# Restaged state-space chunk pipeline beside the projection pairs, with split decay scratch in DRAM and rebalanced SBUF buffer counts

A Trainium2 kernel in Tile, reviewed for correctness before it was run.

## The reference

~~~python
import jax, jax.numpy as jnp
from jax import lax
import numpy as np
D_MODEL = 1024
BATCH = 1
SEQ = 1024
DEPTH = 1
D_CONV = D_MODEL
CONV_A_WIDTH = 3
EXPAND = 2
D_INNER = EXPAND * D_MODEL
HEAD_DIM = 64
N_HEADS = D_INNER // HEAD_DIM
N_GROUPS = 4
D_STATE = 128
SSD_CONV_WIDTH = 4
CHUNK = 128
D_XBC = D_INNER + 2 * N_GROUPS * D_STATE
D_FF = 2816
FFN_CONV_WIDTH = 3
N_IN = 2 * D_MODEL + 3 * D_CONV + D_INNER + D_XBC + N_HEADS
EPS = 1e-5
DT_MIN = 1e-3
DT_MAX = 1e-1
kernel_name = "hybrid_shortconv_ssd_gated_merge_convffn"
def rmsnorm(x, w):
    xf = x.astype(jnp.float32)
    y = xf * lax.rsqrt(jnp.mean(xf * xf, axis=-1, keepdims=True) + EPS)
    return (y * w.astype(jnp.float32)).astype(x.dtype)
def causal_dwconv(x, w):
    k, c = w.shape
    return lax.conv_general_dilated(
        x, w[:, None, :].astype(x.dtype), window_strides=(1,), padding=[(k - 1, 0)],
        dimension_numbers=("NWC", "WIO", "NWC"), feature_group_count=c)
def ssd_chunked_scan(xh, dt, a, bmat, cmat):
    b, s, h, p = xh.shape
    g, n = bmat.shape[-2:]
    j = h // g
    c = s // CHUNK
    x_ = (xh.astype(jnp.float32) * dt[..., None]).reshape(b, c, CHUNK, g, j, p)
    log_a = jnp.moveaxis((dt * a).reshape(b, c, CHUNK, g, j), 2, -1)
    bc = bmat.astype(jnp.float32).reshape(b, c, CHUNK, g, n)
    cc = cmat.astype(jnp.float32).reshape(b, c, CHUNK, g, n)
    a_cum = jnp.cumsum(log_a, axis=-1)
    causal = jnp.tril(jnp.ones((CHUNK, CHUNK), dtype=bool))
    seg = a_cum[..., :, None] - a_cum[..., None, :]
    decay_in = jnp.exp(jnp.where(causal, seg, -jnp.inf))
    cb = jnp.einsum("bclgn,bcsgn->bcgls", cc, bc)
    y_diag = jnp.einsum("bcgjls,bcsgjp->bclgjp", cb[:, :, :, None] * decay_in, x_)
    decay_to_end = jnp.exp(a_cum[..., -1:] - a_cum)
    states = jnp.einsum("bclgn,bcgjl,bclgjp->bcgjpn", bc, decay_to_end, x_)
    chunk_decay = jnp.exp(a_cum[..., -1])
    def step(carry, inp):
        st, dec = inp
        return carry * dec[..., None, None] + st, carry
    init = jnp.zeros((b, g, j, p, n), jnp.float32)
    _, prev = lax.scan(step, init, (jnp.moveaxis(states, 1, 0), jnp.moveaxis(chunk_decay, 1, 0)))
    prev = jnp.moveaxis(prev, 0, 1)
    y_off = jnp.einsum("bclgn,bcgjpn,bcgjl->bclgjp", cc, prev, jnp.exp(a_cum))
    return (y_diag + y_off).reshape(b, s, h, p)
def gated_group_rmsnorm(y, z, w):
    bsz, s, d = y.shape
    yf = (y.astype(jnp.float32) * jax.nn.silu(z.astype(jnp.float32))).reshape(bsz, s, N_GROUPS, d // N_GROUPS)
    yf = yf * lax.rsqrt(jnp.mean(yf * yf, axis=-1, keepdims=True) + EPS)
    return (yf.reshape(bsz, s, d) * w.astype(jnp.float32)).astype(y.dtype)
def hybrid_mixer(u, w_in, conv_a_w, w_a_out, ssd_conv_w, ssd_conv_b, dt_bias, a_log,
                 d_skip, ssd_norm_w, w_s_out, w_o):
    bsz, s, _ = u.shape
    proj = u @ w_in
    sizes = [D_MODEL, D_MODEL, D_CONV, D_CONV, D_CONV, D_INNER, D_XBC, N_HEADS]
    offsets = np.cumsum(sizes)[:-1].tolist()
    gate_a, gate_s, b_a, c_a, v_a, z, xbc, dt_raw = jnp.split(proj, offsets, axis=-1)
    y_a = (b_a * causal_dwconv(c_a * v_a, conv_a_w)) @ w_a_out
    xbc = jax.nn.silu(causal_dwconv(xbc, ssd_conv_w) + ssd_conv_b)
    xs, bs, cs = jnp.split(xbc, [D_INNER, D_INNER + N_GROUPS * D_STATE], axis=-1)
    xh = xs.reshape(bsz, s, N_HEADS, HEAD_DIM)
    dt = jax.nn.softplus(dt_raw.astype(jnp.float32) + dt_bias.astype(jnp.float32))
    a = -jnp.exp(a_log.astype(jnp.float32))
    y = ssd_chunked_scan(xh, dt, a,
                         bs.reshape(bsz, s, N_GROUPS, D_STATE),
                         cs.reshape(bsz, s, N_GROUPS, D_STATE))
    y = y + d_skip.astype(jnp.float32)[:, None] * xh.astype(jnp.float32)
    y = y.reshape(bsz, s, D_INNER).astype(u.dtype)
    y_s = gated_group_rmsnorm(y, z, ssd_norm_w) @ w_s_out
    merged = jax.nn.sigmoid(gate_a) * y_a + jax.nn.sigmoid(gate_s) * y_s
    return merged @ w_o
def conv_gated_mlp(v, w_up, ffn_conv_w, ffn_conv_b, w_down):
    hv = v @ w_up
    h1, h3 = jnp.split(hv, 2, axis=-1)
    h1 = causal_dwconv(h1, ffn_conv_w) + ffn_conv_b
    return (jax.nn.silu(h1) * h3) @ w_down
def setup_inputs(seed: int = 0) -> dict:
    key = jax.random.key(seed)
    ks = jax.random.split(key, 24)
    f32 = jnp.float32
    def nrm(k, shape, scale):
        return jax.random.normal(k, shape, f32) * scale
    dt0 = jnp.exp(jax.random.uniform(ks[9], (DEPTH, N_HEADS), f32)
                  * (np.log(DT_MAX) - np.log(DT_MIN)) + np.log(DT_MIN))
    dt_bias = dt0 + jnp.log(-jnp.expm1(-dt0))
    return {
        "x": nrm(ks[0], (BATCH, SEQ, D_MODEL), 1.0),
        "norm_mix_w": 1.0 + nrm(ks[1], (DEPTH, D_MODEL), 0.02),
        "w_in": nrm(ks[2], (DEPTH, D_MODEL, N_IN), D_MODEL ** -0.5),
        "conv_a_w": nrm(ks[3], (DEPTH, CONV_A_WIDTH, D_CONV), CONV_A_WIDTH ** -0.5),
        "w_a_out": nrm(ks[4], (DEPTH, D_CONV, D_MODEL), D_CONV ** -0.5),
        "ssd_conv_w": nrm(ks[5], (DEPTH, SSD_CONV_WIDTH, D_XBC), SSD_CONV_WIDTH ** -0.5),
        "ssd_conv_b": nrm(ks[6], (DEPTH, D_XBC), 0.02),
        "dt_bias": dt_bias,
        "a_log": jnp.log(jax.random.uniform(ks[7], (DEPTH, N_HEADS), f32, 1.0, 16.0)),
        "d_skip": 1.0 + nrm(ks[8], (DEPTH, N_HEADS), 0.02),
        "ssd_norm_w": 1.0 + nrm(ks[10], (DEPTH, D_INNER), 0.02),
        "w_s_out": nrm(ks[11], (DEPTH, D_INNER, D_MODEL), D_INNER ** -0.5),
        "w_o": nrm(ks[12], (DEPTH, D_MODEL, D_MODEL), D_MODEL ** -0.5),
        "norm_ffn_w": 1.0 + nrm(ks[13], (DEPTH, D_MODEL), 0.02),
        "w_up": nrm(ks[14], (DEPTH, D_MODEL, 2 * D_FF), D_MODEL ** -0.5),
        "ffn_conv_w": nrm(ks[15], (DEPTH, FFN_CONV_WIDTH, D_FF), FFN_CONV_WIDTH ** -0.5),
        "ffn_conv_b": nrm(ks[16], (DEPTH, D_FF), 0.02),
        "w_down": nrm(ks[17], (DEPTH, D_FF, D_MODEL), D_FF ** -0.5),
        "final_norm_w": 1.0 + nrm(ks[18], (D_MODEL,), 0.02),
    }
def reference(x, norm_mix_w, w_in, conv_a_w, w_a_out, ssd_conv_w, ssd_conv_b, dt_bias,
              a_log, d_skip, ssd_norm_w, w_s_out, w_o, norm_ffn_w, w_up, ffn_conv_w,
              ffn_conv_b, w_down, final_norm_w):
    h = x
    for l in range(DEPTH):
        u = rmsnorm(h, norm_mix_w[l])
        h = h + hybrid_mixer(u, w_in[l], conv_a_w[l], w_a_out[l], ssd_conv_w[l], ssd_conv_b[l],
                             dt_bias[l], a_log[l], d_skip[l], ssd_norm_w[l], w_s_out[l], w_o[l])
        v = rmsnorm(h, norm_ffn_w[l])
        h = h + conv_gated_mlp(v, w_up[l], ffn_conv_w[l], ffn_conv_b[l], w_down[l])
    return rmsnorm(h, final_norm_w)
_drawn_inputs = setup_inputs
def setup_inputs(seed=0):
    import zlib
    import numpy as np
    out = dict(_drawn_inputs(seed))
    spreads = {}
    factors = {'ssd_conv_b': 4.161,
     'd_skip': 8.0,
     'ssd_norm_w': 5.981,
     'norm_ffn_w': 4.302,
     'ffn_conv_b': 6.617,
     'final_norm_w': 2.902}
    for name, (base, spread) in spreads.items():
        noise = np.random.default_rng([zlib.crc32(name.encode()), seed]).standard_normal(out[name].shape)
        drawn = base * np.exp(spread * noise) if base else spread * noise
        out[name] = __import__('jax').numpy.asarray(drawn.astype(out[name].dtype))
    for name, factor in factors.items():
        out[name] = (out[name] * factor).astype(out[name].dtype)
    return out
~~~

## The kernel before

This version passed the check below.

Parts that the change does not touch are left out, as marked.

~~~python
from contextlib import ExitStack
import concourse.bass as bass
import concourse.tile as tile
from concourse import mybir
from concourse._compat import with_exitstack
from concourse.masks import make_identity
F32 = mybir.dt.float32
F32R = mybir.dt.float32r
AF = mybir.ActivationFunctionType
ALU = mybir.AluOpType
PSUM = bass.MemoryType.PSUM
DRAM = bass.MemoryType.DRAM
P = 128
SEQ = 1024
DM = 1024
HALF = 512
NK = DM // P
NG = 4
NH = 32
HG = NH // NG
HD = 64
DFF = 2816
NFF = DFF // P
KF = NFF // 2
NCH = SEQ // P
EPS = 1e-5
GA, GS, BA, CA, VA, ZZ, XB, BB, CB = 0, 8, 16, 24, 32, 40, 56, 72, 76
NIN = 80 * P
NRAW, NW, NWX, NBIG, NB4, NC2, NT2, NROW = 4, 11, 4, 14, 3, 6, 3, 6
LO_DVE = ("t1", "b22")
NWAT = 1
BEFORE = (
    ("xb", 16), ("z", 0), ("xb", 18), ("z", 2), ("xb", 20), ("xb", 22), ("xb", 0), ("xb", 2),
)
BESIDE = (
    ("xb", 4), ("z", 4), ("xb", 6), ("z", 6), ("ca", 0), ("ca", 1), ("ba", 0),
    ("xb", 8), ("z", 8), ("xb", 10), ("z", 10), ("ca", 2), ("ca", 3), ("ba", 2),
    ("xb", 12), ("z", 12), ("xb", 14), ("z", 14), ("ca", 4), ("ca", 5), ("ba", 4),
    ("ca", 6), ("ca", 7), ("ba", 6), ("gs", 0), ("gs", 2), ("gs", 4), ("gs", 6), ("ga", 6),
)
D0, DSTEP = 11, 6
LOADS, DECAY, TRANS, NORM = -8, -6, -4, 3
AHEAD = 300
LATE, LATE4, FIN4 = 2, 4, 2
def f32(ap):
    return ap.bitcast(F32)
@with_exitstack
def tile_block(
    ctx: ExitStack,
    tc: tile.TileContext,
    x: bass.AP,
    norm_mix_w: bass.AP,
    w_in: bass.AP,
    w_dt: bass.AP,
    conv_a_w: bass.AP,
    w_a_out: bass.AP,
    ssd_conv_w: bass.AP,
    ssd_conv_b: bass.AP,
    dt_bias: bass.AP,
    a_log: bass.AP,
    d_skip: bass.AP,
    ssd_norm_w: bass.AP,
    w_s_out: bass.AP,
    w_o: bass.AP,
    norm_ffn_w: bass.AP,
    w_up: bass.AP,
    ffn_conv_w: bass.AP,
    ffn_conv_b: bass.AP,
    w_down: bass.AP,
    final_norm_w: bass.AP,
    out: bass.AP,
):
    nc = tc.nc
    pe, dve, act, pool, sp = nc.tensor, nc.vector, nc.scalar, nc.gpsimd, nc.sync
    def mkpool(name, bufs, **kw):
        return ctx.enter_context(tc.tile_pool(name=name, bufs=bufs, **kw))
    cst = mkpool("cst", 1)
    wp = mkpool("wp", 1)
    big = mkpool("big", 1)
    scr = mkpool("scr", 1)
    dram = mkpool("dram", 1, space=DRAM)
    psm = mkpool("psm", 4, space=PSUM)
    mixer = ctx.enter_context(ExitStack())
    scm = mixer.enter_context(tc.tile_pool(name="scm", bufs=1))
    cur = {"b4": scm, "n": NB4}
    def big_tile(name, dt=F32, shape=(P, 4, HALF)):
        return big.tile(list(shape), dt, tag="big", name=name, bufs=NBIG)
    def s4(name):
        return scr.tile([P, SEQ + 4], F32, tag="s4", name=name, bufs=3)
    def b4(name, shape=(P, SEQ)):
        return cur["b4"].tile(list(shape), F32, tag="b4", name=name, bufs=cur["n"])
    def extra_tile(name, dt=F32, shape=(P, 4, HALF)):
        return cur["x"].tile(list(shape), dt, tag="x", name=name, bufs=4)
    def c2(name, dt=F32):
        return scr.tile([P, HALF], dt, tag="c2", name=name, bufs=NC2)
    def t2(name):
        return scr.tile([P, HALF], F32, tag="t2", name=name, bufs=NT2)
    def w2(name, tag="w", dt=F32R):
        return wp.tile([P, HALF], dt, tag=tag, name=name, bufs=NW if tag == "w" else NWX)
    def row(name, w=2 * P):
        return cur["row"].tile([P, w], F32, tag="row", name=name, bufs=NROW)
    def tiny(name, w=1):
        return scr.tile([P, w], F32, tag="tiny", name=name, bufs=12)
    def mm_tile(name):
        return psm.tile([P, HALF], F32, tag="mm", name=name)
    def sd_tile(name):
        return psm.tile([P, HALF], F32, tag="sd", name=name)
    def const(shape, name, src=None):
        t = cst.tile(shape, F32, name=name)
# ... lines 110 to 112 left out
    def split(v, hi, lo, eng=None):
        act.copy(hi, v)
        (eng or pool).tensor_tensor(lo, v, f32(hi), op=ALU.subtract)
    def wsplit(v, name, eng=None, tag="w"):
# ... lines 117 to 119 left out
    def load(src, name):
        raw = wp.tile([P, 1024], F32, tag="raw", name=f"raw_{name}", bufs=NRAW)
# ... lines 122 to 130 left out
    def rms_rows(src, wb, name, dst, junk=None):
        ss = tiny(f"ss_{name}")
        act.activation(dst if junk is None else junk, src, AF.Square, accum_out=ss)
        rs = tiny(f"rs_{name}")
        dve.tensor_scalar(rs, ss, 1.0 / DM, EPS, op0=ALU.mult, op1=ALU.add)
        r = tiny(f"r_{name}")
        pows.append(pool.tensor_tensor(r, rs, nhalf, op=ALU.pow))
        dve.scalar_tensor_tensor(dst, src, r, wb, op0=ALU.mult, op1=ALU.mult)
    def transposed(v, name, f=sd_tile):
        pts = []
        for q in range(2):
            pt = (sd_tile, f)[q](f"pt{q}_{name}")
            for k in range(4):
                kk = 4 * q + k
                pe.transpose(pt[:, k * P : (k + 1) * P], v[:, kk * P : (kk + 1) * P], ident)
            pts.append(pt.rearrange("p (k t) -> p k t", k=4))
        return pts
    COMBOS = ("a11", "a12", "a22", "s1", "s2", "s3", "s4")
    def operand(name, first=True):
        names = COMBOS[:2] if first else COMBOS[2:]
        return {
            c: (big_tile(f"{name}{c}h", F32R), big_tile(f"{name}{c}l", F32R)) for c in names
        }
    def fill_first(A, v, t, name):
        ts = slice(t * P, (t + 1) * P)
        for pt, c in zip(transposed(v, name), ("a11", "a12")):
            split(pt, A[c][0][:, :, ts], A[c][1][:, :, ts], dve)
    def fill_second(A, vts, name):
        pts, sls, sm = [], [], []
        for v, t in vts:
            pts.append(transposed(v, f"{name}{t}", mm_tile))
            sls.append(slice(t * P, (t + 1) * P))
        def piece(nm, i, f):
            return f(f"{nm}_{name}{vts[i][1]}").rearrange("p (k t) -> p k t", k=4)
        def wx(nm):
            return w2(nm, "wx", F32)
        def put(c, i, val, eng=dve):
            split(val, A[c][0][:, :, sls[i]], A[c][1][:, :, sls[i]], eng)
# ... lines 169 to 176 left out
        for i in both:
            put("a22", i, pts[i][1])
            s1.append(piece("s1", i, c2))
            act.copy(s1[i], pts[i][1])
        s3 = [piece("s3", i, wx) for i in both]
        for i in both:
# ... lines 183 to 189 left out
        for i in both:
            put("s3", i, s3[i], pool)
            dve.tensor_tensor(a12[i], a12[i], s1[i], op=ALU.subtract)
            put("s4", i, a12[i])
    def product(ps, c, w, start=True, stop=True):
        hi, lo = (t.rearrange("p (k c) -> p k c", k=4) for t in w)
        n = 0
        for wt, ct in ((hi, c[0]), (hi, c[1]), (lo, c[0])):
            for k in range(4):
                pe.matmul(
                    ps, wt[:, k, :], ct[:, k, :],
                    start=(start and n == 0), stop=(stop and n == 11),
                )
                n += 1
    class Pair:
        def __init__(self, A, src1, src2, name):
            self.A, self.src2, self.name = A, src2, name
            self.r1 = load(src1, f"1{name}")
        def prod(self, c, v, nm, f=mm_tile):
            name = self.name
            ps = f(f"p{nm}{name}")
            eng = dve if nm in LO_DVE else pool
            tag = "wx" if nm in ("t4", "b22") else "w"
            product(ps, self.A[c], wsplit(v, f"{nm}{name}", eng, tag))
            tick()
            return ps
        def first(self, d1, late=False):
            self.d1 = d1
            p = self.prod("a11", self.r1[:, :HALF], "b11")
            self.m1 = c2(f"m1{self.name}")
            act.copy(self.m1, p)
            p = self.prod("a12", self.r1[:, HALF:], "b21")
            dve.tensor_tensor(d1[:, :HALF], self.m1, p, op=ALU.add)
            if not late:
                self.operands()
        def operands(self):
            name, b11 = self.name, self.r1[:, :HALF]
            self.r2 = load(self.src2, f"2{name}")
            self.t1, self.t2 = t2(f"t1{name}"), t2(f"t2{name}")
            pool.tensor_tensor(self.t1, self.r2[:, :HALF], b11, op=ALU.subtract)
            pool.tensor_tensor(self.t2, self.r2[:, HALF:], self.t1, op=ALU.subtract)
        def second(self, d2):
            name, m1, d1 = self.name, self.m1, self.d1
            b21, t1, tb = self.r1[:, HALF:], self.t1, self.t2
            b12, b22 = self.r2[:, :HALF], self.r2[:, HALF:]
            p5 = self.prod("s1", t1, "t1", sd_tile)
            p = self.prod("s2", tb, "t2")
            u2 = c2(f"u2{name}")
            dve.tensor_tensor(u2, m1, p, op=ALU.add)
            t3 = t2(f"t3{name}")
            pool.tensor_tensor(t3, b22, b12, op=ALU.subtract)
            p = self.prod("s3", t3, "t3")
            u3 = c2(f"u3{name}")
            dve.tensor_tensor(u3, u2, p, op=ALU.add)
            dve.tensor_tensor(u2, u2, p5, op=ALU.add)
            dve.tensor_tensor(d2[:, HALF:], u3, p5, op=ALU.add)
            pool.tensor_tensor(tb, tb, b21, op=ALU.subtract)
            p = self.prod("a22", tb, "t4", sd_tile)
            dve.tensor_tensor(d1[:, HALF:], u3, p, op=ALU.subtract)
            p = self.prod("s4", b22, "b22", sd_tile)
            dve.tensor_tensor(d2[:, :HALF], u2, p, op=ALU.add)
    def pair(A, src1, src2, name, d1, d2):
        p = Pair(A, src1, src2, name)
        p.first(d1)
        p.second(d2)
    slots, clock = {}, [None]
    def tick():
        if clock[0] is not None:
            clock[0] += 1
            for f in slots.pop(clock[0], ()):
                f()
    xd_ = [dram.tile([P, 10, SEQ], F32, name=f"ssd_in{g}") for g in range(NG)]
    tad = dram.tile([P, NK, SEQ], F32, name="tad")
    gad = dram.tile([P, NK, SEQ], F32, name="gad")
    gsd = dram.tile([P, NK, SEQ], F32, name="gsd")
    mad = dram.tile([P, NK, SEQ], F32, name="mad")
    acd = dram.tile([P, 2 * P], F32, name="acd")
    yd = [dram.tile([P, 4, SEQ], F32, name=f"yd{g}") for g in range(NG)]
    rd = dram.tile([NG, NCH, P], F32, name="rd")
    ead = dram.tile([P, 2 * P], F32, name="ead")
    ced = dram.tile([P, 2], F32, name="ced")
    hd = dram.tile([NCH, P, DM], F32, name="hd")
    gd = dram.tile([NFF, P, SEQ], F32, name="gd")
    s3d = dram.tile([KF, P, HALF], F32, name="s3d")
    s21d = dram.tile([KF, P, SEQ], F32, name="s21d")
    s4d = dram.tile([KF, P, HALF], F32, name="s4d")
    td = dram.tile([KF, 4, P, HALF], F32, name="td")
    halves = [slice(0, HALF), slice(HALF, SEQ)]
    QT = 2 * P
    zeros = const([P, 4], "zeros")
    dve.memset(zeros, 0.0)
    nw = s4("nw_mix")[:, :DM]
    xs = []
    for t in range(0, NCH, 2):
        xt = big_tile(f"x{t}", shape=(P, 2, DM))
        for i in range(2):
            sp.dma_start(xt[:, i, :], x[(t + i) * P : (t + i + 1) * P, :])
            xs.append(xt[:, i, :])
            if t + i == NWAT:
                sp.dma_start(nw, norm_mix_w.unsqueeze(0).to_broadcast([P, DM]))
    U = operand("u")
    def u_norm(t):
        rms_rows(xs[t], nw, f"x{t}", xs[t], s4(f"sq{t}")[:, :DM])
    for t in range(4):
        u_norm(t)
        fill_first(U, xs[t], t, f"u{t}")
    rows_ = ExitStack()
    tk = scm.tile([P, 3, 2, 4, NH], F32, name="tk")
    cdb = scm.tile([P, 4, NH, 2], F32, name="cdb")
    tri = scm.tile([P, P], F32, name="tri")
    pool.memset(tri, 1.0)
    pool.affine_select(
        out=tri, in_=tri, compare_op=ALU.is_ge, fill=0.0, base=0,
        pattern=[[1, P]], channel_multiplier=-1,
    )
    cur["row"] = rows_.enter_context(tc.tile_pool(name="rowp", bufs=1))
    dt_ps = sd_tile("ps_dt")[:, :QT]
    dt_n = 0
    def dt_weights(v, nm):
        res = []
        for k in range(0, 4, 2):
            hi, lo = (
                w2(f"wdt{nm}{k}{s}")[:, : 2 * 224].rearrange("p (k c) -> p k c", k=2)
                for s in "hl"
            )
            for t in (hi, lo):
                dve.tensor_copy(
                    t, zeros[:, :2].unsqueeze(2).to_broadcast([P, 2, 224])
                )
            split(v[:, k : k + 2, :], hi[:, :, 96:128], lo[:, :, 96:128], dve)
            res.append((hi, lo))
        return res
    def dt_add(w, c, qs):
        nonlocal dt_n
        for q in qs:
            ts = slice((q % 2) * QT, (q % 2 + 1) * QT)
            for wi, ci in ((0, 0), (0, 1), (1, 0)):
                for k in range(4):
                    pe.matmul(
                        dt_ps, w[k // 2][wi][:, k % 2, 96 - 32 * q : 224 - 32 * q],
                        U[c][ci][:, k, ts], start=(dt_n == 0), stop=(dt_n == 95),
# ... lines 331 to 342 left out
    for j in range(0, 4, 2):
# ... lines 344 to 346 left out
        p = Pair(U, w_in[GA + j], w_in[GA + j + 1], f"g{GA + j}")
        p.first(b4(f"gt{j}"), True)
        head.append(p)
    p = Pair(U, w_in[GA + 4], w_in[GA + 5], f"g{GA + 4}")
    p.first(s4("gt4")[:, :SEQ], True)
    head.append(p)
    head[0].operands()
    dt_add(dt1, "s1", (2, 3))
    dt3 = dt_weights(wdf, "3")
    dt_add(dt3, "a22", (2, 3))
    scw = const([P, 24, 4], "scw", ssd_conv_w)
    scb = const([P, 24], "scb", ssd_conv_b)
    dtb = const([P, 1], "dtb", dt_bias)
    nega = const([P, 1], "nega", a_log)
    act.activation(nega, nega, AF.Exp)
    dve.tensor_scalar(nega, nega, -1.0, None, op0=ALU.mult)
    caw = const([P, NK, 3], "caw", conv_a_w)
    fcw = const([P, NFF, 3], "fcw", ffn_conv_w)
    fcb = const([P, NFF], "fcb", ffn_conv_b)
    dsk = const([P, NH // 2], "dsk", d_skip)
    wns = const([P, NH // 2], "wns", ssd_norm_w)
    ones = const([P, P], "ones")
    dve.memset(ones, 1.0)
    def decays(ps):
        zt = row("zt")
        dve.tensor_scalar(zt, ps, dtb, None, op0=ALU.add)
        ee = row("ee")
        act.activation(ee, zt, AF.Abs)
        act.activation(ee, ee, AF.Exp, scale=-1.0)
        s1 = row("s1")
        dve.tensor_scalar(s1, ee, 2.0, None, op0=ALU.add)
        dve.reciprocal(s1, s1)
        dve.tensor_tensor(s1, ee, s1, op=ALU.mult)
        s2 = ee
        dve.tensor_tensor(s2, s1, s1, op=ALU.mult)
        pp = row("pp")
        dve.tensor_scalar(pp, s2, 1.0 / 15, None, op0=ALU.mult)
        for k in (13, 11, 9, 7, 5, 3):
            dve.scalar_tensor_tensor(pp, pp, 1.0 / k, s2, op0=ALU.add, op1=ALU.mult)
        dve.scalar_tensor_tensor(pp, pp, 1.0, s1, op0=ALU.add, op1=ALU.mult)
        dve.tensor_scalar(zt, zt, 0.0, None, op0=ALU.max)
        dtv = s1
        dve.scalar_tensor_tensor(dtv, pp, 2.0, zt, op0=ALU.mult, op1=ALU.add)
        la = zt
        dve.tensor_scalar(la, dtv, nega, None, op0=ALU.mult)
        ac = s2
        for c in range(2):
            cs = slice(c * P, (c + 1) * P)
            dve.tensor_tensor_scan(
                ac[:, cs], ones, la[:, cs], 0.0, op0=ALU.mult, op1=ALU.add
            )
        na = pp
        dve.tensor_scalar(na, ac, -1.0, None, op0=ALU.mult)
        sp.dma_start(acd, na)
        ac3 = ac.rearrange("h (c l) -> h c l", c=2)
        ea = row("ea")
        act.activation(ea, ac, AF.Exp)
        sp.dma_start(ead, ea)
        dd = la
        dve.tensor_tensor(
            dd.rearrange("h (c l) -> h c l", c=2),
            ac3[:, :, P - 1 : P].to_broadcast([P, 2, P]), ac3, op=ALU.subtract,
        )
        act.activation(dd, dd, AF.Exp)
        dve.tensor_tensor(dd, dd, dtv, op=ALU.mult)
        ce = tiny("ce", 2)
        act.activation(ce, ac3[:, :, P - 1], AF.Exp)
        sp.dma_start(ced, ce)
        sp.dma_start(
            cdb.rearrange("p q h c -> p (q h c)"),
            ced.rearrange("q c -> (q c)").unsqueeze(0).to_broadcast([P, 2 * P]),
        )
        tkf = tk.rearrange("p a c q h -> p (a c q h)")
        for b, arrs in enumerate(((ac, dtv), (dd,))):
            w = len(arrs) * QT
            pt = sd_tile(f"tkp{b}")[:, :w]
            for a, arr in enumerate(arrs):
                for c in range(2):
                    o = (2 * a + c) * P
                    pe.transpose(pt[:, o : o + P], arr[:, c * P : (c + 1) * P], ident)
            act.copy(tkf[:, b * HALF : b * HALF + w], pt)
    def ssd_slot(t):
        return (t // 4, t % 4) if t < 16 else ((t - 16) % 4, 4 + (t - 16) // 4)
    def taps(cv, ci, w, b):
        n = w.shape[1]
        act.activation(
            cv, ci[:, n - 1 : n - 1 + SEQ], AF.Identity, scale=w[:, n - 1 : n], bias=b
        )
        for j in range(n - 1):
            dve.scalar_tensor_tensor(
                cv, ci[:, j : j + SEQ], w[:, j : j + 1], cv, op0=ALU.mult, op1=ALU.add
            )
    def conv4(ci, t):
        cv = b4(f"cv{t}")
        taps(cv, ci, scw[:, t, :], scb[:, t : t + 1])
        act.activation(cv, cv, AF.Silu)
        g, slot = ssd_slot(t)
        sp.dma_start(xd_[g][:, slot, :], cv)
    def xbc_pair(t):
        cis = [s4(f"xbc{t + i}") for i in range(2)]
        for ci in cis:
            pool.memset(ci[:, 0:3], 0.0)
        d = [ci[:, 3 : 3 + SEQ] for ci in cis]
        pair(U, w_in[XB + t], w_in[XB + t + 1], f"xb{t}", *d)
        for i in range(2):
            conv4(cis[i], t + i)
    def z_pair(t):
        zs = [b4(f"z{t + i}") for i in range(2)]
        pair(U, w_in[ZZ + t], w_in[ZZ + t + 1], f"z{t}", *zs)
        for i, z in enumerate(zs):
            act.activation(z, z, AF.Silu)
            sp.dma_start(xd_[(t + i) // 4][:, 6 + (t + i) % 4, :], z)
    taken = {}
    def ca_pair(i):
        cc = b4(f"cc{i}")
        pr = s4(f"pr{i}")
        pool.memset(pr[:, 0:2], 0.0)
        pv = pr[:, 2 : 2 + SEQ]
        pair(U, w_in[CA + i], w_in[VA + i], f"cv{i}", cc, pv)
        dve.tensor_tensor(pv, pv, cc, op=ALU.mult)
        dve.tensor_scalar(cc, pv, caw[:, i, 2:3], None, op0=ALU.mult)
        for j in range(2):
            dve.scalar_tensor_tensor(
                cc, pr[:, j : j + SEQ], caw[:, i, j : j + 1], cc, op0=ALU.mult, op1=ALU.add
            )
        taken[i] = cc
    def ba_pair(i0):
        bs = [s4(f"ba{i0 + i}")[:, :SEQ] for i in range(2)]
        pair(U, w_in[BA + i0], w_in[BA + i0 + 1], f"ba{i0}", *bs)
        for i in range(2):
            cc = taken.pop(i0 + i)
            dve.tensor_tensor(cc, cc, bs[i], op=ALU.mult)
            sp.dma_start(tad[:, i0 + i, :], cc)
    def gate_pair(b, dst, j):
        gt = [b4(f"gt{b + j + i}") for i in range(2)]
        pair(U, w_in[b + j], w_in[b + j + 1], f"g{b + j}", *gt)
        gates_done(gt, dst, j)
    def gates_done(gts, dst, j):
        for i, gt in enumerate(gts):
            act.activation(gt, gt, AF.Tanh, scale=0.5)
            sp.dma_start(dst[:, j + i, :], gt)
    for i, p in enumerate(head):
        if i:
            p.operands()
        d2 = b4(f"gt{2 * i + 1}")
        p.second(d2)
        gates_done((p.d1, d2), gad, 2 * i)
    decays(dt_ps)
    rows_.close()
    ssp = mixer.enter_context(tc.tile_pool(name="ssp", bufs=1))
    def heads(t):
        return t.rearrange("p (h d) -> p h d", h=HG)
    def tiles(t):
        return t.rearrange("p (j l) -> p j l", j=4)
    states, stats = {}, {}
    def ssd_chunk(s):
        g, c = divmod(s, NCH)
        nm = f"{g}_{c}"
        q, cc = c // 2, c % 2
        hsl = slice(g * HG, (g + 1) * HG)
        ts = slice(c * P, (c + 1) * P)
        hq = slice(q * NH + g * HG, q * NH + (g + 1) * HG)
        lq = slice(cc * P, (cc + 1) * P)
        inp = ssp.tile([P, 6, P], F32, tag="in", name=f"in{nm}", bufs=2)
        sp.dma_start(inp, xd_[g][:, 0:6, ts])
        xt, bt, ct = inp[:, 0:4, :], inp[:, 4, :], inp[:, 5, :]
        yield
        m = ssp.tile([P, HG, P], F32, tag="m", name=f"m{nm}", bufs=1)
        sp.dma_start(m, acd[hq, lq].unsqueeze(0).to_broadcast([P, HG, P]))
        eb = c2(f"eb{nm}")
        if c > 0:
            for i in range(2):
                sp.dma_start(
                    tiles(eb)[i * HD : (i + 1) * HD],
                    ead[hq.start + i : hq.stop : 2, lq].unsqueeze(0).to_broadcast([HD, 4, P]),
                )
        zt = ssp.tile([P, 4, P], F32, tag="z", name=f"zt{nm}", bufs=1)
        sp.dma_start(zt, xd_[g][:, 6:10, ts])
        for h in range(HG):
            a = tk[:, 0, cc, q, g * HG + h : g * HG + h + 1]
            act.activation(m[:, h, :], m[:, h, :], AF.Relu, bias=a)
        act.activation(m, m, AF.Exp, scale=-1.0)
        yield
        px = sd_tile(f"px{nm}")
        for j in range(4):
            pe.transpose(px[:, j * P : (j + 1) * P], xt[:, j, :], ident)
        pb = sd_tile(f"pb{nm}")[:, :P]
        pe.transpose(pb, bt, ident)
        pc = sd_tile(f"pc{nm}")[:, :P]
        pe.matmul(pc, bt, ct, start=True, stop=True)
        xd = c2(f"xd{nm}")
        dve.tensor_tensor(
            heads(xd), heads(px),
            tk[:, 1, cc, q, hsl].unsqueeze(2).to_broadcast([P, HG, HD]), op=ALU.mult,
        )
        xe = c2(f"xe{nm}")
        for h in range(HG):
            hc = slice(h * HD, (h + 1) * HD)
            act.activation(
                xe[:, hc], px[:, hc], AF.Copy,
                scale=tk[:, 2, cc, q, g * HG + h : g * HG + h + 1],
            )
        pool.tensor_tensor(
            xt, xt, dsk[:, 4 * g : 4 * g + 4].unsqueeze(2).to_broadcast([P, 4, P]), op=ALU.mult,
        )
        bk = ssp.tile([P, P], F32, tag="bk", name=f"bk{nm}", bufs=1)
        act.copy(bk, pb)
        cb = ssp.tile([P, P], F32, tag="cb", name=f"cb{nm}", bufs=1)
        dve.tensor_tensor(cb, pc, tri, op=ALU.mult)
        dve.tensor_tensor(m, m, cb.unsqueeze(1).to_broadcast([P, HG, P]), op=ALU.mult)
        yield
        st = states.get(g)
        pd = sd_tile(f"pd{nm}")
        for h in range(HG):
            i, j = h % 2, h // 2
            pe.matmul(
                pd[i * HD : (i + 1) * HD, j * P : (j + 1) * P],
                xd[:, h * HD : (h + 1) * HD], m[:, h, :], start=True, stop=True,
            )
        if st is not None:
            po = sd_tile(f"po{nm}")
            for j in range(4):
                pe.matmul(
                    po[:, j * P : (j + 1) * P], st[:, j * P : (j + 1) * P], ct,
                    start=True, stop=True,
                )
        if c < NCH - 1:
            pst = sd_tile(f"pst{nm}")
            pe.matmul(pst, bk, xe, start=True, stop=True)
        dve.tensor_tensor(xt, xt, tiles(pd), op=ALU.add)
        if st is not None:
            dve.tensor_tensor(eb, po, eb, op=ALU.mult)
            pool.tensor_tensor(xt, xt, tiles(eb), op=ALU.add)
        if c < NCH - 1:
            if st is None:
                st = ssp.tile([P, HALF], F32, tag="st", name=f"st{g}", bufs=1)
                act.copy(st, pst)
                states[g] = st
            else:
                pool.tensor_tensor(
                    heads(st), heads(st),
                    cdb[:, q, hsl, cc : cc + 1].to_broadcast([P, HG, HD]), op=ALU.mult,
                )
                dve.tensor_tensor(st, st, pst, op=ALU.add)
        dve.tensor_tensor(xt, xt, zt, op=ALU.mult)
        sp.dma_start(yd[g][:, :, ts], xt)
        sq = eb
        act.activation(sq, xt.rearrange("p j l -> p (j l)"), AF.Square)
        dve.tensor_tensor(sq[:, : 2 * P], sq[:, : 2 * P], sq[:, 2 * P :], op=ALU.add)
        dve.tensor_tensor(sq[:, :P], sq[:, :P], sq[:, P : 2 * P], op=ALU.add)
        yield
        pn = sd_tile(f"pn{nm}")[:, :1]
        pe.matmul(pn, sq[:, :P], ones[:, :1], start=True, stop=True)
        rs = tiny(f"yss{nm}")
        dve.tensor_scalar(rs, pn, 1.0 / HALF, EPS, op0=ALU.mult, op1=ALU.add)
        r = tiny(f"yr{nm}")
        pool.tensor_tensor(r, rs, nhalf, op=ALU.pow)
        sp.dma_start(rd[g, c].unsqueeze(1), r)
        yield
    def at(n, f):
        slots.setdefault(n, []).append(f)
    NS = NG * NCH
    for s in range(NS):
        d = D0 + DSTEP * s
        ch = ssd_chunk(s)
        for o in (LOADS, DECAY, TRANS, 0, NORM):
            at(d + o, lambda ch=ch: next(ch))
    def run(kind, i):
        if kind == "xb":
            xbc_pair(i)
        elif kind == "z":
            z_pair(i)
        elif kind == "ca":
            ca_pair(i)
        elif kind == "ba":
            ba_pair(i)
        else:
            gate_pair(*((GA, gad) if kind == "ga" else (GS, gsd)), i)
    for item in BEFORE:
        run(*item)
    clock[0] = 0
    for item in BESIDE:
        run(*item)
    while slots:
        tick()
    clock[0] = None
    mixer.close()
    late = ExitStack()
    cur["x"] = late.enter_context(tc.tile_pool(name="scx", bufs=1))
    def sub(o, p, q, eng=dve):
        eng.tensor_tensor(o, p, q, op=ALU.subtract)
    def add(o, p, q, eng=dve):
        eng.tensor_tensor(o, p, q, op=ALU.add)
    def w_sums(k):
        r, r2 = (s4(f"wd{f}{k}")[:, :SEQ] for f in range(2))
        for f, t in enumerate((r, r2)):
            sp.dma_start(t, w_down[f * KF + k])
        b11, b12 = (r[:, h] for h in halves)
        b21, b22 = (r2[:, h] for h in halves)
        sub(b11, b12, b11)
        sub(b12, b22, b12, pool)
        sub(b22, b22, b11)
        sub(b21, b22, b21, pool)
        for i, t in enumerate((b11, b22, b12, b21)):
            sp.dma_start(td[k, i], t)
    def ta_half(hf, res):
        for q in range(2):
            new = extra_tile if hf and q else big_tile
            hi, lo = new(f"tah{hf}{q}", F32R), new(f"tal{hf}{q}", F32R)
            res.append((hi, lo))
            for k in range(0, 4, 2):
                raw = load(
                    tad[:, 4 * q + k : 4 * q + k + 2, hf * HALF : (hf + 1) * HALF],
                    f"ta{hf}{q}{k}",
                ).rearrange("p (k t) -> p k t", k=2)
                split(raw, hi[:, k : k + 2, :], lo[:, k : k + 2, :], dve)
                yield
    def y_a(hf, ta, beside):
        sl = halves[hf]
# ... lines 666 to 676 left out
    def y_half(hf, res):
        for g in range(NG):
            rb = c2(f"rb{hf}{g}")
            sp.dma_start(
                rb,
                rd[g].rearrange("c p -> (c p)")[halves[hf]].unsqueeze(0).to_broadcast([P, HALF]),
            )
            hi, lo = big_tile(f"yh{hf}{g}", F32R), big_tile(f"yl{hf}{g}", F32R)
            res.append((hi, lo))
            for j in range(0, 4, 2):
# ... lines 687 to 694 left out
                split(raw, hi[:, j : j + 2, :], lo[:, j : j + 2, :], dve)
                yield
    def s_out(hf, ys, beside):
        sl = halves[hf]
# ... lines 699 to 720 left out
    nwf = s4("nw_ffn")[:, :DM]
    sp.dma_start(nwf, norm_ffn_w.unsqueeze(0).to_broadcast([P, DM]))
    def out_proj(mg, t0, nt, parts=(0, 1)):
        for n in parts:
            ns = slice(n * HALF, (n + 1) * HALF)
            pss = [(sd_tile if n == 1 and nt == 4 else mm_tile)(f"wo{n}{t0 + t}") for t in range(nt)]
            for kp in range(4):
# ... lines 728 to 735 left out
                for t in range(nt):
                    tt = (t0 + t) % 4
                    ts = slice(tt * P, (tt + 1) * P)
                    for i in range(2):
                        k = 2 * kp + i
                        mh, ml = (a[:, k % 4, ts] for a in mg[k // 4])
                        wh, wl = ws[i]
                        pe.matmul(pss[t], mh, wh, start=k == 0, stop=False)
                        pe.matmul(pss[t], mh, wl, start=False, stop=False)
                        pe.matmul(pss[t], ml, wh, start=False, stop=k == NK - 1)
            for t in range(nt):
                ht = hs[t0 + t][:, ns]
# ... lines 748 to 754 left out
    def v_norm(t):
        sp.dma_start(hd[t], hs[t])
        v = wp.tile([P, DM], F32, tag="raw", name=f"v{t}", bufs=NRAW)
        rms_rows(hs[t], nwf, f"v{t}", v)
        return v
    def all_sums():
        for k in range(KF):
            w_sums(k)
            yield
    def beside(*gens):
        return lambda j: [next(g, None) for g in gens]
    sums = all_sums()
    ta0, ta1, ys0, ys1 = [], [], [], []
    for _ in ta_half(0, ta0):
        pass
    y_a(0, ta0, beside(y_half(0, ys0)))
    mg0 = s_out(0, ys0, beside(ta_half(1, ta1), sums))
    y_a(1, ta1, beside(y_half(1, ys1), sums))
    load_x(0)
    out_proj(mg0, 0, 4)
# ... lines 775 to 777 left out
    V = operand("v")
# ... lines 779 to 792 left out
    vs = [(v_norm(t), t - 4) for t in (6, 7)]
    ffn_first(0, True)
    with tc.issue_after(pows[-1].ins):
        ffn[0].operands()
# ... lines 797 to 799 left out
    scf = mkpool("scf", 1)
    cur.update(b4=scf, n=NB4 + 1)
    def side(name, src):
        t = scf.tile([P, SEQ], F32, tag="side", name=name, bufs=2)
# ... lines 804 to 821 left out
    for i in range(NFF):
# ... lines 823 to 828 left out
        taps(cv, ci, fcw[:, i, :], fcb[:, i : i + 1])
        act.activation(cv, cv, AF.Silu)
        dve.tensor_tensor(cv, cv, h3, op=ALU.mult)
        sp.dma_start(gd[i], cv)
        g_sums(i, cv, h3)
    nwo = s4("nw_out")[:, :DM]
    sp.dma_start(nwo, final_norm_w.unsqueeze(0).to_broadcast([P, DM]))
    def mms(ps, t, k, aa, bb):
        ts = slice(t * P, (t + 1) * P)
        pe.matmul(ps, aa[0][:, ts], bb[0], start=k == 0, stop=False)
        pe.matmul(ps, aa[0][:, ts], bb[1], start=False, stop=False)
        pe.matmul(ps, aa[1][:, ts], bb[0], start=False, stop=k == KF - 1)
    def operands(name, srcs):
        n = 2 * len(srcs)
        hi = big_tile(f"{name}h", F32R, (P, n, HALF))
        lo = big_tile(f"{name}l", F32R, (P, n, HALF))
        for j, pr in enumerate(srcs):
            raw = wp.tile([P, 2, HALF], F32, tag="raw", name=f"{name}r{j}", bufs=NRAW)
            for x in range(2):
                sp.dma_start(raw[:, x, :], pr[x])
            js = slice(2 * j, 2 * j + 2)
            act.copy(hi[:, js, :], raw)
            if j == 0:
                sub(lo[:, js, :], raw, f32(hi[:, js, :]))
# ... lines 853 to 880 left out
    def rows_pair(t0):
        rt = big_tile(f"r{t0}", shape=(P, 2, DM))
        sp.dma_start(rt, hd[t0 : t0 + 2].rearrange("t p c -> p t c"))
        return [rt[:, 0, :], rt[:, 1, :]]
    sums = {}
    def norm_part(t, n, o):
        sums[t, n] = ss = tiny(f"os{t}{n}")
        act.activation(o, rows[t][:, halves[n]], AF.Square, accum_out=ss)
    def finish(t, o):
        norm_part(t, 1, o)
        rs = tiny(f"ors{t}")
        add(rs, sums[t, 0], sums[t, 1])
        dve.tensor_scalar(rs, rs, 1.0 / DM, EPS, op0=ALU.mult, op1=ALU.add)
        r = tiny(f"or{t}")
# ... lines 895 to 903 left out
    def done1(t, q1, q7):
# ... lines 905 to 907 left out
        m = c2(f"dm1{t}")
        act.copy(m, q1)
        for cs in halves:
            add(rows[t][:, cs], rows[t][:, cs], q1)
# ... lines 912 to 917 left out
    def done2(t, q6, q5):
        m, o = c2(f"dm2{t}"), rows[4 + t]
        act.copy(m, q6)
        add(o[:, :HALF], o[:, :HALF], q6)
        add(m, m, q5)
# ... lines 923 to 943 left out
    def done4(t, q3):
        o1, o2 = (rows[t][:, cs] for cs in halves)
        add(o2, o2, q3)
        r = finish(t, q3)
        act.activation(o1, o1, AF.Copy, scale=r)
        dve.scalar_tensor_tensor(o2, o2, r, nwo[:, HALF:], op0=ALU.mult, op1=ALU.mult)
        for cs in halves:
            sp.dma_start(out[t * P : (t + 1) * P, cs], rows[t][:, cs])
    sweep("d4", srcs4, 1, LATE4, done4, AHEAD, beside=finish_second)
def layout(inputs):
# ... lines 954 to 962 left out
    return {
# ... lines 964 to 971 left out
        "dt_bias": np.tile(a["dt_bias"][0], 4)[:, None],
        "a_log": np.tile(a["a_log"][0], 4)[:, None],
        "d_skip": np.ascontiguousarray(np.repeat(a["d_skip"][0], HD).reshape(NH // 2, P).T),
        "ssd_norm_w": np.ascontiguousarray(a["ssd_norm_w"][0].reshape(NH // 2, P).T),
        "w_s_out": cols(a["w_s_out"][0], NK, P),
# ... lines 977 to 984 left out
def kernel(**inputs):
# ... lines 986 to 992 left out
    for name, a in layout(inputs).items():
        a = np.ascontiguousarray(a)
        arrays[f"in_{name}"] = a
        args.append(
            nc.dram_tensor(f"in_{name}", a.shape, mybir.dt.from_np(a.dtype), kind="ExternalInput").ap()
        )
    args.append(nc.dram_tensor("out_0", (SEQ, DM), F32, kind="ExternalOutput").ap())
    with tile.TileContext(nc, schedule_with_timeline_sim=True) as tc:
        tile_block(tc, *args)
    r = run_bass_kernel_spmd(nc, [arrays], core_ids=[0])
    return r.results[0]["out_0"].reshape(1, SEQ, DM)
~~~

## The change

The change spreads each state-space chunk over six stages instead of five, so that its loads start eleven products ahead and its squares and norm run later, off the critical path of the projection products. The decay matrix `m` is double-buffered and loaded with the other chunk inputs, and the decay tables `acd` and `ead` are laid out per half so that each chunk's broadcast reads contiguous rows. The reduced squares go to their own small tile so that `eb` is free sooner. One weight staging buffer is given up to pay for the second `m`.

~~~diff
--- before.py
+++ after.py
@@ -25,9 +25,9 @@
 NCH = SEQ // P
 EPS = 1e-5
 GA, GS, BA, CA, VA, ZZ, XB, BB, CB = 0, 8, 16, 24, 32, 40, 56, 72, 76
 NIN = 80 * P
-NRAW, NW, NWX, NBIG, NB4, NC2, NT2, NROW = 4, 11, 4, 14, 3, 6, 3, 6
+NRAW, NW, NWX, NBIG, NB4, NC2, NT2, NROW = 3, 11, 4, 14, 3, 6, 3, 6
 LO_DVE = ("t1", "b22")
 NWAT = 1
 BEFORE = (
     ("xb", 16), ("z", 0), ("xb", 18), ("z", 2), ("xb", 20), ("xb", 22), ("xb", 0), ("xb", 2),
@@ -37,10 +37,10 @@
     ("xb", 8), ("z", 8), ("xb", 10), ("z", 10), ("ca", 2), ("ca", 3), ("ba", 2),
     ("xb", 12), ("z", 12), ("xb", 14), ("z", 14), ("ca", 4), ("ca", 5), ("ba", 4),
     ("ca", 6), ("ca", 7), ("ba", 6), ("gs", 0), ("gs", 2), ("gs", 4), ("gs", 6), ("ga", 6),
 )
-D0, DSTEP = 11, 6
-LOADS, DECAY, TRANS, NORM = -8, -6, -4, 3
+D0, DSTEP = 12, 6
+STAGES = LOADS, DECAY, TRANS, DIAG, SQUARES, NORM = -11, -6, -4, 0, 3, 6
 AHEAD = 300
 LATE, LATE4, FIN4 = 2, 4, 2
 def f32(ap):
     return ap.bitcast(F32)
@@ -262,12 +262,12 @@
     tad = dram.tile([P, NK, SEQ], F32, name="tad")
     gad = dram.tile([P, NK, SEQ], F32, name="gad")
     gsd = dram.tile([P, NK, SEQ], F32, name="gsd")
     mad = dram.tile([P, NK, SEQ], F32, name="mad")
-    acd = dram.tile([P, 2 * P], F32, name="acd")
+    acd = dram.tile([2, P, P], F32, name="acd")
     yd = [dram.tile([P, 4, SEQ], F32, name=f"yd{g}") for g in range(NG)]
     rd = dram.tile([NG, NCH, P], F32, name="rd")
-    ead = dram.tile([P, 2 * P], F32, name="ead")
+    ead = dram.tile([2, P, P], F32, name="ead")
     ced = dram.tile([P, 2], F32, name="ced")
     hd = dram.tile([NCH, P, DM], F32, name="hd")
     gd = dram.tile([NFF, P, SEQ], F32, name="gd")
     s3d = dram.tile([KF, P, HALF], F32, name="s3d")
@@ -396,13 +396,15 @@
                 ac[:, cs], ones, la[:, cs], 0.0, op0=ALU.mult, op1=ALU.add
             )
         na = pp
         dve.tensor_scalar(na, ac, -1.0, None, op0=ALU.mult)
-        sp.dma_start(acd, na)
+        for c in range(2):
+            sp.dma_start(acd[c], na[:, c * P : (c + 1) * P])
         ac3 = ac.rearrange("h (c l) -> h c l", c=2)
         ea = row("ea")
         act.activation(ea, ac, AF.Exp)
-        sp.dma_start(ead, ea)
+        for c in range(2):
+            sp.dma_start(ead[c], ea[:, c * P : (c + 1) * P])
         dd = la
         dve.tensor_tensor(
             dd.rearrange("h (c l) -> h c l", c=2),
             ac3[:, :, P - 1 : P].to_broadcast([P, 2, P]), ac3, op=ALU.subtract,
@@ -505,29 +507,28 @@
         q, cc = c // 2, c % 2
         hsl = slice(g * HG, (g + 1) * HG)
         ts = slice(c * P, (c + 1) * P)
         hq = slice(q * NH + g * HG, q * NH + (g + 1) * HG)
-        lq = slice(cc * P, (cc + 1) * P)
         inp = ssp.tile([P, 6, P], F32, tag="in", name=f"in{nm}", bufs=2)
         sp.dma_start(inp, xd_[g][:, 0:6, ts])
         xt, bt, ct = inp[:, 0:4, :], inp[:, 4, :], inp[:, 5, :]
+        m = ssp.tile([P, HG, P], F32, tag="m", name=f"m{nm}", bufs=2)
+        sp.dma_start(m, acd[cc, hq].unsqueeze(0).to_broadcast([P, HG, P]))
         yield
-        m = ssp.tile([P, HG, P], F32, tag="m", name=f"m{nm}", bufs=1)
-        sp.dma_start(m, acd[hq, lq].unsqueeze(0).to_broadcast([P, HG, P]))
+        for h in range(HG):
+            a = tk[:, 0, cc, q, g * HG + h : g * HG + h + 1]
+            act.activation(m[:, h, :], m[:, h, :], AF.Relu, bias=a)
+        act.activation(m, m, AF.Exp, scale=-1.0)
+        yield
         eb = c2(f"eb{nm}")
         if c > 0:
             for i in range(2):
                 sp.dma_start(
                     tiles(eb)[i * HD : (i + 1) * HD],
-                    ead[hq.start + i : hq.stop : 2, lq].unsqueeze(0).to_broadcast([HD, 4, P]),
+                    ead[cc, hq.start + i : hq.stop : 2].unsqueeze(0).to_broadcast([HD, 4, P]),
                 )
         zt = ssp.tile([P, 4, P], F32, tag="z", name=f"zt{nm}", bufs=1)
         sp.dma_start(zt, xd_[g][:, 6:10, ts])
-        for h in range(HG):
-            a = tk[:, 0, cc, q, g * HG + h : g * HG + h + 1]
-            act.activation(m[:, h, :], m[:, h, :], AF.Relu, bias=a)
-        act.activation(m, m, AF.Exp, scale=-1.0)
-        yield
         px = sd_tile(f"px{nm}")
         for j in range(4):
             pe.transpose(px[:, j * P : (j + 1) * P], xt[:, j, :], ident)
         pb = sd_tile(f"pb{nm}")[:, :P]
@@ -589,15 +590,17 @@
                 )
                 dve.tensor_tensor(st, st, pst, op=ALU.add)
         dve.tensor_tensor(xt, xt, zt, op=ALU.mult)
         sp.dma_start(yd[g][:, :, ts], xt)
+        yield
         sq = eb
         act.activation(sq, xt.rearrange("p j l -> p (j l)"), AF.Square)
         dve.tensor_tensor(sq[:, : 2 * P], sq[:, : 2 * P], sq[:, 2 * P :], op=ALU.add)
-        dve.tensor_tensor(sq[:, :P], sq[:, :P], sq[:, P : 2 * P], op=ALU.add)
+        sums = ssp.tile([P, P], F32, tag="ss", name=f"ss{nm}", bufs=1)
+        dve.tensor_tensor(sums, sq[:, :P], sq[:, P : 2 * P], op=ALU.add)
         yield
         pn = sd_tile(f"pn{nm}")[:, :1]
-        pe.matmul(pn, sq[:, :P], ones[:, :1], start=True, stop=True)
+        pe.matmul(pn, sums, ones[:, :1], start=True, stop=True)
         rs = tiny(f"yss{nm}")
         dve.tensor_scalar(rs, pn, 1.0 / HALF, EPS, op0=ALU.mult, op1=ALU.add)
         r = tiny(f"yr{nm}")
         pool.tensor_tensor(r, rs, nhalf, op=ALU.pow)
@@ -608,9 +611,9 @@
     NS = NG * NCH
     for s in range(NS):
         d = D0 + DSTEP * s
         ch = ssd_chunk(s)
-        for o in (LOADS, DECAY, TRANS, 0, NORM):
+        for o in STAGES:
             at(d + o, lambda ch=ch: next(ch))
     def run(kind, i):
         if kind == "xb":
             xbc_pair(i)
~~~

## The check

The check is the build for the chip, then a run in the instruction-level simulator with its race detector on. The run must end, and the outputs must be finite and agree with the reference within bounds. The ways it can end:

A. it passes
B. a data race: two accesses to the same memory (SBUF, PSUM or DRAM) that nothing orders, a PSUM bank conflict among them
C. a semaphore race: a wait that different increments can meet, or an increment or clear that is not ordered with a wait and can change what the wait sees
D. deadlock or hang: instructions wait on each other for ever, whether the build finds the cycle, the simulator stops, or the run times out
E. NaN or inf turns up in an output or on the way
F. wrong values: finite, but they differ from the reference by more than the check allows
G. a read of memory that was never written or still holds another tile's data, or an access out of bounds
H. the build refuses the kernel: no space, an operand or instruction that the hardware rules do not allow, or a check of the builder such as low-precision accumulation
I. the chip stops the program with an error

## The review, before the run

**Space.** `raw` loses one 4 KiB slot per partition. `ssp` gains 4 KiB for the second `m` and 512 B for `ss`. By tile shapes, `scm` plus `ssp` grows from 32256 B to 36864 B. With the smaller `wp`, the mixer phase then equals the old peak, which was the 32768 B `scx` pool beside the larger `wp`. It should fit.

**Stages.** `ssd_chunk` now has six yields and `STAGES` has six offsets, so no `next` overruns. The first loads fall at 12 - 11 = tick 1, which `tick()` does reach. The last norm is at 198 + 6 = 204; the 29 pairs give 203 ticks and `while slots: tick()` drains the rest.

**DRAM order.** Group 1 loads at tick 49, and its `xb` and `z` pairs end by 28. Group 2 loads at 97, with pairs done by 77. Group 3 loads at 145, with pairs done by 126. Every read follows its write in code, so the tracked dependency orders it. `acd[cc, hq]` is [8, 128], and the strided `ead` slice is [4, 128]. Both select the same values as before.

**`m`, two slots.** It is written at d-11 and last read at d. Chunk s+2 writes it at d+1. Safe.

**`in`, two slots.** Chunk s+2 loads at d+1, while chunk s still reads `xt` at d+3 for the squares. That load waits, but the squares need nothing from it, so there is no cycle.

**`c2`, six slots.** `eb` of s and of s+1, `xd`, `xe`, `m1`, `u2` and `u3` can want seven. The seventh waits for the squares of s, which depend on that chunk's own diagonal stage and, through the one-slot `ss`, on the norm matmul of s-1. Slower, but not circular. `sums` is a local name and its tile is fully written before the matmul.

**`raw`, now three slots.** This deserves the least trust, because the count applies to every user of the tag, not only to pairs beside the chunks. An ordinary pair needs two slots, `r1` and `r2`. The head phase is different:

- The loop `for j in range(0, 4, 2)` builds two `Pair`s with `first(..., True)`.
- A third follows with `p = Pair(U, w_in[GA + 4], w_in[GA + 5], ...)` and `p.first(s4("gt4")[:, :SEQ], True)`.
- Each constructor runs `self.r1 = load(src1, ...)`, and `late=True` skips `operands()`.

So three `r1` tiles have been written before `head[0].operands()` runs `self.r2 = load(self.src2, ...)`.

None of the three can be released by then:

- The first pair's `r1` is read by `pool.tensor_tensor(self.t1, self.r2[:, :HALF], b11, ...)`, which needs the `r2` being requested. It is read again in `second` by `pool.tensor_tensor(tb, tb, b21, ...)`.
- The other two `r1` tiles are held for their own `operands()` and `second`, whose `r2` loads come later under the same tag.

First writes within a tag keep code order, so the first `r2` cannot overtake the third `r1`. The demand is 3 + 1 = 4 slots, exactly the old `NRAW`, and now there are 3. The `r2` DMA waits for a slot, and the slot waits for instructions that read that `r2`. Reordering other ready work cannot break this. No left-out line can release an `r1` early, since its later readers are visible. The build should report that allocation cannot proceed.

The FFN entry also stacks four: two `v_norm` tiles, `r1`, then `ffn[0].operands()`. There the `v` tiles should be freed by transposes that do not need `r2`, so it would likely only stall.

**Numerics.** The arithmetic is unchanged: same sums, same order, and `ss` holds what `sq[:, :P]` held.

Chances: A 5%, B 1%, C 0.5%, D 89%, E 0.5%, F 1%, G 1%, H 1.5%, I 0.5%.

Forecast: D

## The result

The version deadlocked.

~~~text
DeadlockException: Deadlock detected!
Tile raw_2g0_585 (needed by I-586, InstDMACopy from kernel.py::122) is waiting for a slot of tag 'raw' of pool 'wp' (bufs=3); all of that tag's slots are held by raw_1g0_387, raw_1g2_505, raw_1g4_545.
Tile xbc18_1346 (needed by I-1348, InstMemset from kernel.py::450) is waiting for a slot of tag 's4' of pool 'scr' (bufs=3); all of that tag's slots are held by gt4_547, xbc16_1040, xbc17_1041.
If the tiles on a line above must be live at the same time, raise bufs= for their tag or give some of them another tag.
  line 1003, in kernel: with tile.TileContext(nc, schedule_with_timeline_sim=True) as tc:
~~~

## The repair

A later version passed the same check. Against the failing version:

~~~diff
--- before.py
+++ after.py
@@ -111,20 +111,20 @@
             sp.dma_start(t, src)
         return t
     def split(v, hi, lo, eng=None):
         act.copy(hi, v)
         (eng or pool).tensor_tensor(lo, v, f32(hi), op=ALU.subtract)
     def wsplit(v, name, eng=None, tag="w"):
         hi, lo = w2(f"h_{name}", tag), w2(f"l_{name}", tag)
         split(v, hi, lo, eng)
         return hi, lo
-    def load(src, name):
-        raw = wp.tile([P, 1024], F32, tag="raw", name=f"raw_{name}", bufs=NRAW)
+    def load(src, name, pool=None):
+        raw = (pool or wp).tile([P, 1024], F32, tag="raw", name=f"raw_{name}", bufs=2 if pool else NRAW)
         sp.dma_start(raw, src)
         return raw
     ident = const([P, P], "ident")
     make_identity(nc, ident)
     nhalf = const([P, 1], "nhalf")
     dve.memset(nhalf, -0.5)
     epsc = const([P, 1], "epsc")
     dve.memset(epsc, EPS)
     pows = []
@@ -196,21 +196,21 @@
         n = 0
         for wt, ct in ((hi, c[0]), (hi, c[1]), (lo, c[0])):
             for k in range(4):
                 pe.matmul(
                     ps, wt[:, k, :], ct[:, k, :],
                     start=(start and n == 0), stop=(stop and n == 11),
                 )
                 n += 1
     class Pair:
-        def __init__(self, A, src1, src2, name):
+        def __init__(self, A, src1, src2, name, pool=None):
             self.A, self.src2, self.name = A, src2, name
-            self.r1 = load(src1, f"1{name}")
+            self.r1 = load(src1, f"1{name}", pool)
         def prod(self, c, v, nm, f=mm_tile):
             name = self.name
             ps = f(f"p{nm}{name}")
             eng = dve if nm in LO_DVE else pool
             tag = "wx" if nm in ("t4", "b22") else "w"
             product(ps, self.A[c], wsplit(v, f"{nm}{name}", eng, tag))
             tick()
             return ps
         def first(self, d1, late=False):
@@ -338,19 +338,19 @@
     dt_add(dt2, "a12", (0, 1))
     wdf = row("wdf").rearrange("p (k c) -> p k c", k=NK)[:, :4, :]
     pool.tensor_tensor(wdf, wdt[:, 4:, :], wdt[:, :4, :], op=ALU.subtract)
     head = []
     U.update(operand("u", False))
     for j in range(0, 4, 2):
         for t in (4 + j, 5 + j):
             u_norm(t)
         fill_second(U, [(xs[t], t - 4) for t in (4 + j, 5 + j)], "u")
-        p = Pair(U, w_in[GA + j], w_in[GA + j + 1], f"g{GA + j}")
+        p = Pair(U, w_in[GA + j], w_in[GA + j + 1], f"g{GA + j}", cur["row"])
         p.first(b4(f"gt{j}"), True)
         head.append(p)
     p = Pair(U, w_in[GA + 4], w_in[GA + 5], f"g{GA + 4}")
     p.first(s4("gt4")[:, :SEQ], True)
     head.append(p)
     head[0].operands()
     dt_add(dt1, "s1", (2, 3))
     dt3 = dt_weights(wdf, "3")
     dt_add(dt3, "a22", (2, 3))
~~~

## Which parts matter

Each of these was run through the same check:

- only the part of the repair at lines 120 to 121 (from `def load(src, name):`) of the failing version: deadlocked, as before
- the repair without its part at lines 347 to 347 (from `p = Pair(U, w_in[GA + j], w_in[GA + j + 1], f"g{GA + j}")`) of the failing version: deadlocked, as before

## Why

**The fault.** The line that breaks the kernel is `NRAW, NW, NWX, NBIG, NB4, NC2, NT2, NROW = 3, 11, 4, 14, 3, 6, 3, 6`. It takes tag `raw` of pool `wp` from four slots to three. The head phase, which the change does not otherwise touch, needs four tiles of that tag live at once.

**The holders.** Two trips of `for j in range(0, 4, 2):` each build a `Pair`, and a third follows with `p = Pair(U, w_in[GA + 4], w_in[GA + 5], f"g{GA + 4}")`. Each constructor runs `self.r1 = load(...)`, which takes one `raw` slot. All three call `first(..., True)`, so `operands()` is skipped. The names give `raw_1g0`, `raw_1g2` and `raw_1g4`, the three holders in the message.

**The waiter.** After them in code order, `head[0].operands()` runs `self.r2 = load(self.src2, ...)`. That is `raw_2g0`, and the message puts it at the DMA inside `load`.

**The cycle.** Every holder has a remaining reader that cannot run before the waiter.
- `raw_1g0` is read by `pool.tensor_tensor(self.t1, self.r2[:, :HALF], b11, op=ALU.subtract)`, which reads the tile being waited for. `second` reads it again as `b21`.
- `raw_1g2` and `raw_1g4` are held for their own `operands()` and `second`. Those need `r2` tiles of the same tag, first written after `raw_2g0`.

So the `raw_2g0` load waits for a slot, and no slot is freed until work that needs that load, or a later load of the same tag, has run. The demand is 3 + 1 = 4. The version before had exactly four slots and passed.

**The `s4` line is a consequence.** `gt4`, `xbc16` and `xbc17` hold the three `s4` slots, and `xbc18` comes after them in code. `gt4` is the third pair's `d1`, finished only in its `second`, which needs that pair's `r2`. `xbc16` and `xbc17` are filled by a `pair` whose loads also come later under `raw`. None of them can be freed while `raw` is stuck. The repair changes nothing in tag `s4` and passes.

**The repair.** `load` and `Pair.__init__` gain a `pool` argument, and the loop passes `cur["row"]`. The first two `r1` tiles then use a two-slot `raw` tag in `rowp`. Of the head pairs' tiles only the third `r1` and the `r2` tiles remain in `wp`, and three slots are enough.

The runs of parts agree. The `load` edit alone deadlocks, since nobody passes a pool. The repair without its edit to the call in the loop deadlocks too. The constructor edit carries the argument between them and was not tried alone. This is a cure: each of the four live tiles gets a place, and no check is weakened.

The borrowed space is sound. Both tiles have their last reads in `second` in the head loop, before `rows_.close()`. By tile shapes `rowp` becomes 6 KiB + 8 KiB = 14 KiB, less than the 19.5 KiB of `ssp`, which opens after it closes.

**Lines not involved.** `STAGES`, `D0`, the reshaped `acd` and `ead`, the second `m` and the `ss` tile stay as they are in the passing repair, as does `NRAW` at 3.

**Not settled.** Restoring `NRAW` to 4 in the failing version would meet the demand, but it was not run. By the shapes it would lift the mixer phase 4 KiB above the earlier peak, and whether that fits is not shown.

## On a chip

No chip program came out of this version: the build raised the deadlock on leaving `TileContext`, as the tool message shows, so nothing reached the simulator or a chip. The cycle lies in slot allocation and is not an artefact of the simulator's timing; what a chip would do with such tiles sharing a slot is not shown.

## The review in hindsight

The review named the cause, the place and the letter. The deciding step was to leave the chunk pipeline, where most of the change lies, and apply the smaller count to every user of the tag: "The demand is 3 + 1 = 4 slots, exactly the old `NRAW`, and now there are 3." It also showed for each holder that the next reader cannot run before the waiting load, which separates a deadlock from a stall. The three holders and the waiter are those of the tool message.

Its other closed suspicions held up. The repair keeps the stages, the double-buffered `m`, the `eb` and `ss` changes and `NRAW` at 3, and passes. That includes the FFN entry, which the review judged "would likely only stall"; the pass shows that it does not deadlock, not whether it stalls.

It did not foresee the second line of the message, on tag `s4`. That line follows from the first and does not alter the verdict, so this is no real flaw.

## What to carry to other kernels

When a buffer count is lowered to pay for another buffer, count the live tiles of that tag in every phase that uses it, not only in the phase being tuned. Look hardest at code that starts several objects and finishes them later: each started one pins a slot, and the first finishing load needs one more. If every holder has a remaining reader that depends on the waiting load, directly or through a tile of the same tag first written after it, it is a deadlock and not a stall; a reader that merely stands later in the code may be scheduled earlier. When several tags appear in a deadlock message, find the one whose holders depend on its own waiter before changing the others.
